# A change to a kernel

A Trainium2 kernel in Tile. Each change is traced through the code before it is run; then its result is given, and at the end why.

## The inputs

From the reference program:

~~~python
D_MODEL = 1024
BATCH = 1
SEQ = 2048
DEPTH = 1
N_META = 16
D_SSM = D_MODEL // 2
D_POOL = D_MODEL - D_SSM
SSM_GROUP = 16
SSM_GROUPS = D_SSM // SSM_GROUP
SSM_STATE = 64
POOL_WINDOWS = (2, 4, 8, 16)
POOL_GROUPS = len(POOL_WINDOWS)
POOL_GROUP_DIM = D_POOL // POOL_GROUPS
D_FF = ((8 * D_MODEL // 3 + 255) // 256) * 256
STEP_MIN = 1e-3
STEP_MAX = 1e-1
EPS = 1e-6
_first_inputs = first_inputs
_narrow_inputs = first_inputs
CHUNK = 64
D_MIX = D_MODEL
D_ATT = D_MIX // 2
N_ATT_HEADS = 8
ATT_HEAD_DIM = D_ATT // N_ATT_HEADS
LEFT_CHUNKS = 8
BAND = (LEFT_CHUNKS + 1) * CHUNK
REL_CLIP = 128
D_GLA_V = D_MIX - D_ATT
N_GLA_HEADS = 4
D_GLA_K = D_GLA_V // 2
GLA_HEAD_K = D_GLA_K // N_GLA_HEADS
GLA_HEAD_V = D_GLA_V // N_GLA_HEADS
GLA_LOW_RANK = 16
GLA_TAU = 16.0
D_PLE = 256
LN_EPS = 1e-5
RMS_EPS = 1e-6
DEEPNORM_ALPHA = (2.0 * DEPTH) ** 0.25
DEEPNORM_BETA = (8.0 * DEPTH) ** -0.25
D_IN_PROJ = 4 * D_ATT + 2 * D_GLA_K + 2 * D_GLA_V + GLA_LOW_RANK
def setup_inputs(seed=0):
    out = dict(first_inputs(seed))
    for name, value in second_inputs(seed + 1).items():
        if name != "x":
            out[name + "_2"] = value
    return out
def setup_inputs(seed=0):
    import zlib
    import numpy as np
    out = dict(_drawn_inputs(seed))
    spreads = {}
    factors = {}
    for name, (base, spread) in spreads.items():
        noise = np.random.default_rng([zlib.crc32(name.encode()), seed]).standard_normal(out[name].shape)
        drawn = base * np.exp(spread * noise) if base else spread * noise
        out[name] = __import__('jax').numpy.asarray(drawn.astype(out[name].dtype))
    for name, factor in factors.items():
        out[name] = (out[name] * factor).astype(out[name].dtype)
    return out
~~~

## The kernel

This version passes the check below. Parts that the changes do not touch are left out, as marked.

~~~python
from contextlib import ExitStack
import concourse.bass as bass
import concourse.tile as tile
from concourse import mybir
F32 = mybir.dt.float32
F32R = mybir.dt.float32r
I32 = mybir.dt.int32
AF = mybir.ActivationFunctionType
ALU = mybir.AluOpType
PSUM = bass.MemoryType.PSUM
D = 1024
KT = 8
# ... lines 13 to 15 left out
BLOCKS = ((0, 272), (272, 384), (656, 384), (1040, 384), (1424, 384), (1808, 256))
NBLK = len(BLOCKS)
NB = 384
T = 8
NCH = L // T
NCR = S // T
# ... lines 22 to 24 left out
NFF = 22
EPS = 1e-6
# ... lines 27 to 30 left out
class Build:
# ... lines 32 to 37 left out
    def ts(self, o, x, s1, op0, s2=None, op1=None, eng=None):
        kw = {} if op1 is None else {"op1": op1}
        (eng or self.dve).tensor_scalar(out=o, in0=x, scalar1=s1, scalar2=s2, op0=op0, **kw)
    def stt(self, o, x, s, y, op0, op1):
        return self.dve.scalar_tensor_tensor(out=o, in0=x, scalar=s, in1=y, op0=op0, op1=op1)
    def fn(self, o, x, func, **kw):
        return self.act.activation(out=o, in_=x, func=func, **kw)
    def load(self, o, i):
        self.nc.sync.dma_start(out=o, in_=i)
    def store(self, o, i):
        self.nc.scalar.dma_start(out=o, in_=i)
    def rstd(self, p, ps, n, scale, eps, name, bufs=1, keep=None):
        v = (keep or p).tile([128, n], F32, tag=name, name=name, bufs=bufs)
        self.ts(v, ps, scale, ALU.mult, eps, ALU.add)
        return self.rsqrt(p, v, n)
    def rsqrt(self, p, v, n):
        y = p.tile([128, n], F32, tag="rs_y", name="rs_y")
        self.fn(y, v, AF.Abs_reciprocal_sqrt)
        t = p.tile([128, n], F32, tag="rs_t", name="rs_t")
        self.tt(t, y, y, ALU.mult)
        self.stt(t, t, -0.5, v, ALU.mult, ALU.mult)
        self.stt(v, t, 1.5, y, ALU.add, ALU.mult)
        return v
    def load_raw(self, wp, src, shape, keep=None, eng=None):
        if keep is not None and keep is self.fin:
            raw = keep.tile(shape, F32, tag=f"wr{shape[1]}", name="wr", bufs=1)
        else:
            raw = wp.tile(shape, F32, tag="wr", name="wr", bufs=2)
        self.load(raw, src)
        return raw, wp, shape, keep, eng
    def split_w(self, raw, wp, shape, keep=None, eng=None):
# ... lines 69 to 74 left out
        bufs, n = wp.bufs, ""
# ... lines 76 to 83 left out
        hi = p.tile(shape, F32R, tag="wh" + n, name="wh", bufs=bufs)
        self.fn(hi, raw, AF.Copy)
        lo = p.tile(shape, F32R, tag="wl" + n, name="wl", bufs=bufs)
        self.tt(lo, raw, hi.bitcast(F32), ALU.subtract, eng=eng or self.pool)
# ... lines 88 to 90 left out
    def weights(self, stage):
        a, sh = self.a, [128, KT, 128]
        if stage == "out":
            for _ in range(3):
                for m in range(8):
                    yield a["w_out"][m], sh, None, None if m % 2 else self.dve
            return
        for _ in range(2):
            for j in range(NFF):
                yield a["w_down"][j], sh, None, None
        if stage == "down0":
            return
        for _ in range(2):
            for src, n in (("w_av", 256), ("w_in_2", 16), ("w_gv", 264), ("w_in_2", 20)):
                if src == "w_in_2":
                    for m in range(n - 16 and 16, n):
                        yield a[src][m], sh, None, None
                else:
                    for i in range(4):
                        yield a[src][i // 2, i % 2], [128, 4, n], None, None
        def gate(m, keep=None):
            yield a["w_ple_gate_2"][m], sh, keep, self.dve if m % 2 else None
            yield a["w_ple_2"][m], [128, 2, 128], keep, self.dve
        for b in range(4):
            for m in range(8):
                yield a["w_out_2"][m], sh, None, self.dve if m % 2 else None
                if b == 3 and m >= 3:
                    yield from gate(m, self.fin)
            for m in range(8 if b < 3 else 3):
                yield from gate(m)
    def get_w(self, ahead=1):
        def more():
            d = next(self.w_all, None)
            if d is not None:
                self.w_raw.append(self.load_raw(self.wp, *d))
            return bool(self.w_raw)
        while len(self.w_next) < 1 + ahead and (self.w_raw or more()):
            self.w_next.append(self.split_w(*self.w_raw.pop(0)))
        if not self.w_raw:
            more()
        return self.w_next.pop(0)
    def mm3(self, ps, hi, lo, xh, xl, first=True, last=True):
# ... lines 133 to 167 left out
    def phase_mix(self):
# ... lines 169 to 180 left out
        with ExitStack() as ctx:
            sp = self.sp = ctx.enter_context(tc.tile_pool(name="ssm", bufs=1))
            psx = self.psx = ctx.enter_context(tc.tile_pool(name="psx", bufs=2, space=PSUM))
            xp = ctx.enter_context(tc.tile_pool(name="xa", bufs=1, side="right"))
            wp = self.wpa = ctx.enter_context(tc.tile_pool(name="wpa", bufs=4, side="right"))
            psa = ctx.enter_context(tc.tile_pool(name="psa", bufs=4, space=PSUM, side="right"))
            self.rq = xp.tile([128, 16], F32, name="rq")
            self.rt = xp.tile([128, 17], F32, name="rt")
            self.dve.memset(self.rt, 1.0)
            with tc.tile_pool(name="sst", bufs=1) as self.st_:
                ws = []
                for b in range(NBLK):
# ... lines 193 to 200 left out
                    for m in range(4):
                        us.append(self.mix_u(b, m, ws[m], xh, xl, xp, psa))
                        next(us[m], None)
                        if m == 1:
                            self.mix_rstd(b, psa)
                            for u in us:
                                next(u, None)
# ... lines 208 to 213 left out
            self.sr = ctx.enter_context(tc.tile_pool(name="ssr", bufs=2))
            self.ssm_stat_setup()
            gen, self.ssm_n = self.ssm_all(), 0
            ws = [self.load_w(wp, a["w_in_v"][q], [128, KT, 128], eng=self.dve if q % 2 else None) for q in range(4)]
            todo, n, prev = [], 0, None
            for b in range(NBLK):
                xh, xl = self.mix_load(b, xp)
                for i, c in self.tiles_of(b):
                    vt = self.mix_v(i, c, ws, xh, xl, xp, psa)
                    if prev is not None:
                        todo.append(self.mix_pool(i, vt, prev, xp, psa))
                        if len(todo) > 1:
                            next(todo[-2], None)
                        if len(todo) > 2:
                            next(todo[-3], None)
                        if len(todo) > 3:
# ... lines 230 to 236 stand in the diff
                    next(t, None)
                todo.pop(0)
            for _ in gen:
                pass
            self.ssm_rstd()
    def tiles_of(self, b):
        t0, n = BLOCKS[b]
        out, c = [], 0
        if b == 0:
            out.append((0, slice(0, NMETA)))
            c = NMETA
        while c < n:
            out.append((1 + (t0 + c - NMETA) // 128, slice(c, c + 128)))
            c += 128
        return out
    def mix_bands(self, xp):
# ... lines 253 to 260 left out
        for m, w in enumerate(WINDOWS):
# ... lines 262 to 275 left out
        self.same = self.sr.tile([128, T, 16], F32, name="same", bufs=1)
# ... lines 277 to 282 left out
        ps = self.psx.tile([128, NCR], F32, tag="y", name="yst")
        self.pe.matmul(ps, lhsT=self.same.rearrange("p a b -> p (a b)"), rhs=self.yacc, start=True, stop=True)
# ... lines 285 to 298 left out
    def mix_load(self, b, xp):
        a, g1 = self.a, self.vec["norm1_g"]
        t0, n = BLOCKS[b]
        xv = a["x"].rearrange("(k p) t -> p k t", p=128)
        his, los = [], []
        for q in range(4):
            raw = xp.tile([128, 2, NB], F32, tag="xraw", name="xraw", bufs=3)[:, :, 0:n]
# ... lines 306 to 316 left out
    def mix_square(self, b, xp):
        t0 = BLOCKS[b][0]
# ... lines 319 to 324 left out
    def mix_rstd(self, b, psa):
        tiles = self.tiles_of(b)
        t0, n = BLOCKS[b]
# ... lines 328 to 331 left out
        ps = psa.tile([128, NB], F32, tag="acc", name="r1_ps")
# ... lines 333 to 338 left out
    def mix_u(self, b, m, w, xh, xl, xp, psa):
        hi, lo = w
        t0, n = BLOCKS[b]
        ps = psa.tile([128, NB], F32, tag="acc", name="acc")[:, 0:n]
# ... lines 343 to 351 left out
    def mix_v(self, i, c, ws, xh, xl, xp, psa):
        n = c.stop - c.start
        ps = psa.tile([128, 512], F32, tag="acc", name="acc")
        for k in range(KT):
# ... lines 356 to 359 left out
            self.pe.matmul(ps[0:n], lhsT=xl[k][:, c], rhs=hi, start=False, stop=(k == KT - 1))
# ... lines 361 to 363 left out
    def mix_pool(self, i, vt, prev, xp, psa):
        ps = psa.tile([128, 4, 128], F32, tag="acc", name="band_ps")
        for m in range(4):
            cs = slice(m * 128, m * 128 + 128)
# ... lines 368 to 370 left out
        pt = xp.tile([128, 4, 128], F32, tag="vp", name="vp", bufs=3)
        self.fn(pt, ps, AF.Copy)
        yield
        ps2 = psa.tile([128, 4, 128], F32, tag="acc", name="pw_ps")
# ... lines 375 to 378 left out
        t0 = (i - 1) * 128
        self.store(self.yp_d[:, t0:t0 + 128].rearrange("(m p) t -> p m t", p=128), yt)
        sq = self.wpa.tile([128, KT, 128], F32, tag="wr", name="vsq", bufs=2)[:, 0:4]
        self.fn(sq, yt, AF.Square)
# ... lines 383 to 395 stand in the diff
        def pt(name, shape=None):
            return sp.tile(shape or [128, G], F32, name=name)
        def tmp(name, shape=None, bufs=1):
            return self.st_.tile(shape or [128, G], F32, tag="tmp_" + name, name="tmp_" + name, bufs=bufs)
# ... lines 400 to 406 left out
        def exp_exact(o, x):
            k, r, p = tmp("k"), tmp("r"), tmp("p")
            ts(r, x, -87.0, ALU.max, 88.0, ALU.min)
            ts(k, r, 1.4426950408889634, ALU.mult, MAGIC, ALU.add)
            ts(k, k, MAGIC, ALU.subtract)
            stt(r, k, -0.693359375, r, ALU.mult, ALU.add)
            stt(r, k, 2.12194440e-4, r, ALU.mult, ALU.add)
            ts(p, r, 1.0 / 5040.0, ALU.mult)
            for c in (1.0 / 720.0, 1.0 / 120.0, 1.0 / 24.0, 1.0 / 6.0, 0.5, 1.0):
                stt(p, p, c, r, ALU.add, ALU.mult)
            ki = self.st_.tile([128, G], I32, tag="tmp_ki", name="tmp_ki")
            ts(k, k, 127.0, ALU.add, 8388608.0, ALU.mult)
            self.dve.tensor_copy(out=ki, in_=k)
            stt(o, p, 1.0, ki.bitcast(F32), ALU.add, ALU.mult)
# ... lines 421 to 510 left out
        for _ in range(3):
# ... lines 512 to 566 left out
    def sl(self, name, shape, bufs=2):
        return self.sp.tile(shape, F32, tag=name, name=name, bufs=bufs)
    def ssm_build(self, bt):
        psx, a, tl = self.psx, self.a, self.sl
# ... lines 571 to 588 left out
        ps = psx.tile([128, GB, 128], F32, tag="y", name="m1t_ps")
# ... lines 590 to 593 left out
        ps = psx.tile([16, GB, 128], F32, tag="y", name="k_ps")
# ... lines 595 to 625 left out
    def ssm_run(self, bt):
        psx, tt, pool = self.psx, self.tt, self.pool
        def tl(name, shape, bufs=2):
            return self.sr.tile(shape, F32, tag=name, name=name, bufs=bufs)
# ... lines 630 to 635 left out
        for g in range(GB):
# ... lines 637 to 663 left out
            sq = self.yacc if gi == 0 else tl("th", [128, NCR])
            self.fn(sq, YO[:, g], AF.Square)
            if gi:
                tt(self.yacc, self.yacc, sq, ALU.add, eng=pool)
            self.ssm_n += 1
            yield True
        self.store(self.by_group(self.ys_d, bt), YO)
    def split(self, o_hi, o_lo, x, eng=None):
        self.fn(o_hi, x, AF.Copy)
        self.tt(o_lo, x, o_hi.bitcast(F32), ALU.subtract, eng=eng or self.pool)
    def add_sq(self, s, x, first, eng=None):
        if first:
            self.fn(s, x, AF.Square)
            return
        t = self.tmp("sq", 2)
        self.fn(t, x, AF.Square)
        self.tt(s, s, t, ALU.add, eng=eng or self.pool)
    def total(self, s, psp=None, tag="st", bufs=1):
        if psp is None and self.ffn:
            tag, bufs = "ps", 8
        ps = (psp or self.ps).tile([128, 512], F32, tag=tag, name="st", bufs=bufs)
        hi = self.tp.tile([128, 512], F32R, tag="sq", name="sq", bufs=2)
        self.tot_n += 1
        lo = self.tp.tile([128, 512], F32R, tag="rr" if self.fp is not None and self.tot_n % 2 else "rs_t", name="sl")
        self.fn(hi, s, AF.Copy)
        self.tt(lo, s, hi.bitcast(F32), ALU.subtract)
        self.pe.matmul(ps, lhsT=self.ones_r, rhs=hi, start=True, stop=False)
        self.pe.matmul(ps, lhsT=self.ones_r, rhs=lo, start=False, stop=True)
        return ps
# ... lines 693 to 699 stand in the diff
            self.tp = ctx.enter_context(tc.tile_pool(name="tmp", bufs=1, side="right"))
            self.wp = ctx.enter_context(tc.tile_pool(name="wring", bufs=2, side="right"))
            self.xr = [x0, ctx.enter_context(tc.tile_pool(name="xring1", bufs=20, side="right"))]
            self.x_n = 0
            self.g2s = self.tp.tile([128, 4], F32, name="g2s")
            self.ts(self.g2s, self.vec["ssm_norm_g"], 0.5, ALU.mult)
            self.hb = self.tp.tile([128, KT], F32, name="hb")
            self.ts(self.hb, self.vec["b_ple_gate_2"], 0.5, ALU.mult)
            self.r2, self.acc = {}, {}
            self.w_all, self.w_raw, self.w_next = self.weights("out"), [], []
            with tc.tile_pool(name="ffn", bufs=1) as self.fp:
                self.xr.append(self.fp)
                with tc.tile_pool(name="psf", bufs=8, space=PSUM) as self.ps:
                    self.ffn = True
                    self.w_next.append(self.get_w(0))
                    self.xm = {b: [None] * KT for b in range(4)}
                    for part in (1, 0):
                        ins = [self.mix_in(b, part) for b in (0, 1)]
                        self.bg = ins
                        self.run_bg()
                        if part:
                            start = self.mix_start()
                    self.bg = [self.mix_in(b, part) for b in (2, 3) for part in (1, 0)]
# ... lines 723 to 730 stand in the diff
                        self.gu_half(half)
                        self.run_bg()
                        if half == 0:
                            self.bias_table()
                            self.bg = [self.gu_in(1)]
                        else:
# ... lines 737 to 749 stand in the diff
            self.ps_p = ctx.enter_context(tc.tile_pool(name="psp", bufs=2, space=PSUM))
            self.ps_v = ctx.enter_context(tc.tile_pool(name="psv", bufs=2, space=PSUM))
            with tc.tile_pool(name="att", bufs=1) as self.ap_, tc.tile_pool(name="gla", bufs=1) as self.gp, \
                    tc.tile_pool(name="pss", bufs=1, space=PSUM) as self.ps_s, \
                    tc.tile_pool(name="pst", bufs=2, space=PSUM) as self.ps_t:
# ... lines 755 to 773 left out
            with tc.tile_pool(name="fin", bufs=1) as self.fin, tc.tile_pool(name="psn", bufs=2, space=PSUM) as self.ps_n:
                self.out_block(3, xin)
    def x1(self, name, at=None):
# ... lines 777 to 784 left out
    def xtile(self, at=None):
        return self.x1("xh", at), self.x1("xl", at)
    def tmp(self, tag, bufs=1, name=None):
        return self.tp.tile([128, 512], F32, tag=tag, name=name or tag, bufs=bufs)
    def bg_step(self, n=1):
        while n and self.bg:
            if next(self.bg[0], None) is None:
                self.bg.pop(0)
            else:
                n -= 1
# ... lines 795 to 800 left out
    def mix_in(self, b, part):
        t0 = b * 512
# ... lines 803 to 809 left out
        for k in range(4):
            x = self.xtile()
            raw, f = self.tmp("raw", 4), self.tmp("t", 2)
            if part:
                self.load(raw, self.yp_d[k * 128:(k + 1) * 128, t0:t0 + 512])
                self.stt(f, raw, self.vec["pool_norm_g"][:, k:k + 1], r, ALU.mult, ALU.mult)
            else:
                self.load(by_t(raw), self.ys_d[k, :, :, t0 // T:t0 // T + 64].rearrange("t p c -> p t c"))
                self.stt(by_c(f), raw.rearrange("p (t c) -> p c t", t=T), self.g2s[:, k:k + 1],
# ... lines 819 to 823 left out
    def mix_mm(self, ps, w, b, part):
        ks = range(4 * part, 4 * part + 4)
        x = self.xm[b]
        self.mm3(ps, [w[0][:, k] for k in ks], [w[1][:, k] for k in ks], [x[k][0] for k in ks], [x[k][1] for k in ks],
                 first=part == 1, last=part == 0)
    def mix_ps(self):
        return self.ps.tile([128, 512], F32, tag="ps", name="mo", bufs=8)
    def mix_start(self):
        out = []
        for m in range(2):
            w = self.get_w(0 if m else 1)
            pss = [self.mix_ps() for _ in range(2)]
            for i in range(2):
# ... lines 837 to 845 stand in the diff
                for part in (1, 0)[m < len(start):]:
                    self.mix_mm(pss[i], w, b, part)
                c = slice(b * 512, b * 512 + 512)
                xr, h = self.tmp("raw", 4), self.tmp("t", 2)
                self.load(xr, a["x"][m * 128:(m + 1) * 128, NMETA + c.start:NMETA + c.stop])
# ... lines 851 to 863 stand in the diff
            t = self.fp.tile([128, 512], F32, tag="ls", name="r2", bufs=3)
            self.load(t, self.r2_d[2 * half + i:2 * half + i + 1].to_broadcast([128, 512]))
            r.append(t)
        self.xg = {p: [] for p in (1, 2, 6, 5, 7, 3, 4)}
        g = self.vec["norm2_g"]
        for k in range(4):
            x = {p: self.xtile() for p in self.xg}
            four = []
            for kk, i in ((k, 0), (k, 1), (k + 4, 0), (k + 4, 1)):
                t0 = half * 1024 + i * 512
                f = self.tmp("raw", 4)
                self.load(f, self.h1_d[kk * 128:(kk + 1) * 128, t0:t0 + 512])
                self.stt(f, f, g[:, kk:kk + 1], r[i], ALU.mult, ALU.mult)
                four.append(f)
            b11, b12, b21, b22 = four
            t1 = self.tmp("t", 2)
            self.tt(t1, b12, b11, ALU.subtract)
            self.halves(x[1], b11)
            self.halves(x[2], b21)
            self.tt(b11, b22, t1, ALU.subtract)
            self.halves(x[6], b11, self.pool)
            self.halves(x[5], t1)
            self.tt(b12, b22, b12, ALU.subtract)
            self.halves(x[7], b12)
            self.halves(x[3], b22, self.pool)
            self.tt(b21, b21, b11, ALU.subtract)
            self.halves(x[4], b21)
# ... lines 891 to 906 stand in the diff
            w[p] = (h[:, lo4], l_[:, lo4])
# ... lines 908 to 913 stand in the diff
        self.tt(s2, ru[:, hi4], ru[:, lo4], ALU.subtract)
        th = self.fp.tile([128, 4, 128], F32R, tag="wth", name="wth", bufs=1)
        tl = self.fp.tile([128, 4, 128], F32R, tag="wtl", name="wtl", bufs=1)
        self.halves((th, tl), s2)
        put(6, None, th, tl)
        self.tt(rg[:, lo4], rg[:, lo4], s2, ALU.add)
        self.tt(rg[:, hi4], rg[:, hi4], s2, ALU.subtract)
        yield 1
        sh = self.fp.tile([128, KT, 128], F32R, tag="wsh", name="wsh", bufs=1)
        sl = self.fp.tile([128, KT, 128], F32R, tag="wsl", name="wsl", bufs=1)
        self.halves((sh, sl), rg)
        put(5, 3, sh, sl)
        yield 1
# ... lines 927 to 935 stand in the diff
            x = self.xg[p]
            ks = range(4)
            for k in ks:
                for n, (l_, r_) in enumerate(((hi, 0), (hi, 1), (lo, 0))):
                    self.pe.matmul(ps, lhsT=l_[:, k], rhs=x[k][r_], start=(first and k == n == 0),
                                   stop=(k == 3 and n == 2), skip_group_check=True)
        def bank(name):
            return self.ps.tile([128, 512], F32, tag="ps", name=name, bufs=8)
        def gated(g):
            th = self.tmp("raw", 4)
            self.fn(th, g, AF.Tanh, scale=0.5)
# ... lines 947 to 953 stand in the diff
            w = self.gw
            nw = self.gu_w(j + 1) if j + 1 < NFF else iter(())
            pa, pb = bank("pa"), bank("pb")
            product(pa, 1, True, False)
            s1 = self.tmp("t", 2)
            self.fn(s1, pa, AF.Copy)
            product(pb, 2, True, True)
# ... lines 961 to 966 stand in the diff
            pc = bank("pc")
            product(pc, 5, True, False)
            p5 = self.tmp("raw", 4)
            self.fn(p5, pc, AF.Copy)
            next(nw, None)
            product(pa, 7, False, False)
            self.tt(p5, pa, p5, ALU.add)
            product(pc, 3, False, True)
# ... lines 975 to 1027 stand in the diff
        for i in range(2):
            xs = []
            for k in range(KT):
                n = 20 + i * 16 + 2 * k
                xs += self.load_x(self.h2_d, slice(i * 512, i * 512 + 512), k + 1, k, int(n % 36 >= 16))
                yield 1
            self.xs1.append(xs)
    def norm(self, b):
# ... lines 1036 to 1069 stand in the diff
        self.tt(sr, r, r, ALU.mult)
        self.tt(sr, sr, pv, ALU.mult)
# ... lines 1072 to 1085 stand in the diff
    def pump(self, n=1.0):
        self.credit = min(self.credit + n * self.rate, 3.0)
        while self.credit >= 1 and self.fill and self.fill[0][0] <= self.stage:
            self.credit -= 1
            self.advance()
    def advance(self):
        if next(self.fill[0][1], None) is None:
            self.fill.pop(0)
    def drain(self, block):
        while self.fill and not {("a", block), ("g", block)} <= self.made:
            self.advance()
    def both(self, x, nx, y, ny):
        c = 0
        while nx or ny:
            c += ny
            if nx and next(x, None) is None:
# ... lines 1102 to 1104 left out
            while c >= nx and ny:
                c -= nx
                if next(y, None) is None:
# ... lines 1108 to 1112 left out
    def mmp(self, ps, w, x):
        hi, lo = w
        for k in range(0, KT, 4):
            ks = range(k, k + 4)
            self.mm3(ps, [hi[:, j] for j in ks], [lo[:, j] for j in ks], [x[j][0] for j in ks], [x[j][1] for j in ks],
                     first=k == 0, last=k == 4)
            self.pump(0.5)
    def load_x(self, src, cols, n=KT, k0=0, at=None):
        xs = []
        for k in range(k0, n):
            raw = self.tmp("raw", 4)
            self.load(raw, src[k * 128:(k + 1) * 128, cols])
            x = self.xtile(at)
            self.fn(x[0], raw, AF.Copy)
            self.tt(x[1], raw, x[0].bitcast(F32), ALU.subtract)
            xs.append(x)
# ... lines 1129 to 1134 stand in the diff
            return self.slot([128, 512], F32, "ev")
        return self.tmp("s", 2) if self.ev_n % 4 < 2 else self.tmp("t", 2)
    def proj_half(self, half, part, xs):
        a = self.a
        t0 = half * 1024
        def tokens(src, n, done):
# ... lines 1141 to 1147 stand in the diff
                        whi, wlo = ws[k // 4]
                        xh, xl = x[k][0][:, c], x[k][1][:, c]
                        self.pe.matmul(pt, lhsT=xh, rhs=whi[:, k % 4], start=(k == 0), stop=False)
                        self.pe.matmul(pt, lhsT=xh, rhs=wlo[:, k % 4], start=False, stop=False)
                        self.pe.matmul(pt, lhsT=xl, rhs=whi[:, k % 4], start=False, stop=(k == KT - 1))
                    self.pump(0.5)
                    done(cb, t0 + t * 128, pt)
                    if half == part == 0:
                        self.bg_step()
        def put_v(cb, t, pt):
            o = self.evac().bitcast(F32R).rearrange("p (j e x d) -> p j e x d", j=2, e=2, x=2)
            pv = pt.rearrange("p (j e d) -> p j e d", j=2, e=2)
            for e in range(2):
                self.fn(o[:, :, e, e], pv[:, :, e], AF.Copy)
            for e in range(2):
                self.tt(o[:, :, e, 1 - e], pv[:, :, e], o[:, :, e, e].bitcast(F32), ALU.subtract)
            self.store(self.vh_d[t:t + 128, cb * 512:(cb + 1) * 512], o.rearrange("p j e x d -> p (j e x d)").bitcast(F32))
        def put_gv(cb, t, pt):
# ... lines 1166 to 1170 left out
            self.store(self.gv_d[t:t + 128, cb * 264:(cb + 1) * 264], o)
        if part == 0:
            tokens(a["w_av"], 256, put_v)
        for dst, tiles, scale in ((("q", 4, -0.125), ("k", 4, 1.0)),
                                  (("ag_d", 4, 1.0), ("gq_d", 2, 0.125), ("gk_d", 2, 1.0), ("gg_d", 4, 1.0)))[part]:
            if dst == "gg_d":
                tokens(a["w_gv"], 264, put_gv)
# ... lines 1178 to 1184 stand in the diff
                        hi, lo = (self.evac().bitcast(F32R) for _ in range(2))
                        self.fn(hi, pt, AF.Copy, scale=scale)
                        self.stt(lo, pt, scale, hi.bitcast(F32), ALU.mult, ALU.subtract)
                        self.store(getattr(self, dst + "h_d")[r, c], hi.bitcast(F32))
                        self.store(getattr(self, dst + "l_d")[r, c], lo.bitcast(F32))
                        if half == part == 0:
                            self.bg_step()
# ... lines 1192 to 1195 left out
                    else:
                        self.ts(o, pt, scale, ALU.mult)
                    self.store(getattr(self, dst)[r, c], o)
    def bias_table(self):
        for h in range(8):
            e = self.fp.tile([128, KT, 128], F32, tag="wru", name="e", bufs=2).rearrange("p a b -> p (a b)")
            self.load(e[:, 511:768], self.a["rel_rev"][:, h])
            self.ts(e[:, 511:768], e[:, 511:768], -1.0, ALU.mult)
            self.dve.tensor_copy(out=e[:, 0:511], in_=e[:, 511:512].to_broadcast([128, 511]))
            self.store(self.eb_d[:, h * 768:(h + 1) * 768], e[:, 0:768])
# ... lines 1206 to 1208 left out
        for pt in self.PT:
            self.pool.memset(pt[0].bitcast(F32)[:, 3], 0.0)
            self.pool.memset(pt[2].bitcast(F32)[:, 0], 0.0)
    def att_block(self, nb):
        p = self.ap_
        prev = None
        for pr in range(4):
            ao = p.tile([128, 512], F32, tag="ao", name="ao", bufs=2)
            for e in range(2):
                h = 2 * pr + e
                bias = p.tile([128, 640], F32, tag="bias", name="bias", bufs=2)
# ... lines 1220 to 1280 left out
    def att_turn(self, cur, ch):
# ... lines 1282 to 1286 left out
        tp = self.ps_t.tile([128, 4, 128], F32, tag="t", name="tp")
# ... lines 1288 to 1293 left out
    def att_out(self, cur):
        e, nb, i2, kt0, VH, ao, blocks, pr = cur
        p = self.ap_
        pv = self.ps_v.tile([128, 256], F32, tag="v", name="pv")
# ... lines 1298 to 1306 left out
        tmp = self.tmp("sq", 2)[:, 0:256]
# ... lines 1308 to 1387 left out
        self.fn(az, z, AF.Abs, bias=b)
        self.ts(mn, z, b, ALU.add, 0.0, ALU.min)
        self.fn(az, az, AF.Exp, scale=-1.0)
        self.fn(az, az, AF.Ln, bias=self.ones[:, 0:1])
# ... lines 1392 to 1395 left out
        self.fn(eL, Lc, AF.Exp, scale=1.0 / 16)
        self.fn(en, Lc, AF.Exp, scale=-1.0 / 16)
# ... lines 1398 to 1400 left out
        self.fn(ed, ed, AF.Exp, scale=1.0 / 16)
# ... lines 1402 to 1414 left out
        tt(kp, k, eL, ALU.mult, eng=self.pool)
        tt(ed, k, ed, ALU.mult, eng=self.pool)
        return en, kp, ed, dec, gv, tl("O", [128, 2, 256])
    def gla_inner(self, u, pr):
        kn, kp, kd, dec, gv, O = u
        cs = slice(pr * 128, pr * 128 + 128)
        tp = self.ps_t.tile([128, 2, 64], F32, tag="t", name="ktps")
# ... lines 1422 to 1425 left out
        at, kt = self.attm[pr % 2], self.ktp[pr % 2]
# ... lines 1427 to 1437 left out
        at, kt = x
# ... lines 1439 to 1460 left out
    def gla_norm(self, u, nb, hp):
        O = u[5]
        c0 = slice(nb * 256, (nb + 1) * 256)
        sq = self.tmp("sq", 2)
        self.fn(sq, O.rearrange("p a b -> p (a b)"), AF.Square)
        ps = self.total(sq, self.ps_v, "v", 2)
        rr = self.rstd(self.tp, ps, 512, 1.0 / 128, EPS, "rr")
# ... lines 1468 to 1471 left out
        self.fn(gt, gg, AF.Tanh, scale=0.5)
# ... lines 1473 to 1484 left out
    def out_block(self, b, xin, nxt=None):
        a, vec = self.a, self.vec
# ... lines 1487 to 1489 left out
        rr, xin, kept = [], None, []
# ... lines 1491 to 1533 left out
        pt = self.ps_p.tile([128, n], F32, tag="p", name="pg")
# ... lines 1535 to 1540 left out
        self.last = ia, self.stt(r, th, 0.5, r, ALU.mult, ALU.add)
    def last_gates(self, c, rr, pp, ws):
        N = 256
        norms = []
        tiles = [self.x1("res", 0).bitcast(F32) for _ in range(KT)]
        for m in range(3):
            self.out_gate(m, self.get_w(), self.get_w(), rr, pp, tiles[m], slice(0, 512))
        for part in range(2):
            cs = slice(part * N, part * N + N)
            res = [t[:, cs] for t in tiles]
            sz = self.fin.tile([128, N], F32, tag="sz", name="sz", bufs=1)
# ... lines 1552 to 1565 left out
        for _ in range(2):
            next(norms[1], None)
    def last_norm(self, cols, h, pm, N, last):
        vec, p = self.vec, self.fin
        mz = p.tile([128, N], F32, tag="mz", name="mz", bufs=1)
        self.ts(mz, pm, 1.0 / D, ALU.mult)
        pv = self.ps_n.tile([128, N], F32, tag="v", name="pv", bufs=2)
        for k in range(KT):
            self.tt(h[k], h[k], mz, ALU.subtract, eng=self.pool if k % 3 == 2 else self.dve)
            sq = p.tile([128, N], F32, tag="sq", name="sq", bufs=3)
            self.fn(sq, h[k], AF.Square)
            if not last and k < 7:
                if k:
                    self.tt(sv, sq0 if k == 1 else sv, sq, ALU.add, eng=self.pool)
                else:
                    sq0, sv = sq, p.tile([128, N], F32, tag="sv", name="sv", bufs=1)
# ... lines 1582 to 1592 left out
    def out_norm(self, b, h):
        vec = self.vec
        sz = self.tmp("s", 2)
# ... lines 1596 to 1598 left out
        ps = self.total(sz, self.ps_v, "v", 2)
        mz, sv = self.tmp("s", 2), self.tmp("s", 2)
# ... lines 1601 to 1605 left out
        ps = self.total(sv, self.ps_v, "v", 2)
# ... lines 1607 to 1612 left out
def layouts(i):
# ... lines 1614 to 1621 left out
    def w(m):
        K,N=m.shape
# ... lines 1624 to 1669 left out
~~~

## The check

Each version is built for the chip and then run in the instruction-level simulator with its race detector on. The run must end, and the outputs must be finite and agree with the reference within bounds. A version can fail by a data race, a semaphore race, a deadlock, NaN or inf, wrong values, a read of memory that it has not written, or a refusal by the build. The simulator fills memory that was never written with NaN and refuses most reads of bytes that still belong to an earlier tile. Tile gives a tile its slot at its first write; tiles of one tag take their slots in the order in which the code first writes them, while other ready work may be reordered; a deadlock over slots is found when the kernel is built. The race detector takes semaphore waits and drains, with what follows from them, as order. Queue order serves between TensorE's matmuls and transposes, except in the row-tile case below; on another engine it does not order a compute instruction's write after an earlier compute instruction's read, whatever the distance. It also counts as data races, when nothing orders them, two engines on one PSUM bank and 32-partition quadrant, reads included; two matmuls from different row tiles of one tiling mode into one bank and quadrant; and two Pool instructions in which different Q7 cores both read or both write the same 16 partitions, the cores being counted from each operand's start partition. A wait on an engine's compute instruction covers its earlier compute instructions. Most reads of SBUF or PSUM bytes last written under another tensor's name are refused, padding included.

## Change 1, to the kernel above

~~~diff
--- before.py
+++ after.py
@@ -230,7 +230,7 @@
                             next(todo.pop(0), None)
                     prev = vt
                     n += 1
-                    while n * 32 >= self.ssm_n * 17 and next(gen, None):
+                    while n * 27 >= self.ssm_n * 17 and next(gen, None):
                         pass
             while todo:
                 for t in todo:
@@ -383,13 +383,13 @@
         for n in (2, 1):
             self.tt(sq[:, 0:n], sq[:, 0:n], sq[:, n:2 * n], ALU.add, eng=self.pool)
         yield
-        ps3 = self.psx.tile([128, 1], F32, tag="y", name="vst")
+        ps3 = psa.tile([128, 1], F32, tag="acc", name="vst")
         self.pe.matmul(ps3, lhsT=sq[:, 0], rhs=self.ones[:, 0:1], start=True, stop=True)
         self.ts(self.rq[:, i - 1:i], ps3, 1.0 / 512.0, ALU.mult, EPS, ALU.add)
-        if i % 4 == 0:
-            v = self.rq[:, i - 4:i]
-            self.rsqrt(self.sr, v, 4)
-            self.store(self.ryp_d[:, t0 - 384:t0 + 128].rearrange("o (i p) -> p (o i)", p=128), v)
+        if i % 8 == 0:
+            v = self.rq[:, i - 8:i]
+            self.rsqrt(self.sr, v, 8)
+            self.store(self.ryp_d[:, t0 - 896:t0 + 128].rearrange("o (i p) -> p (o i)", p=128), v)
     def ssm_params(self):
         sp, a = self.sp, self.a
         tt, ts, stt = self.tt, self.ts, self.stt
@@ -693,7 +693,7 @@
     def phase_main(self):
         tc = self.tc
         self.tot_n, self.credit, self.rate, self.fill, self.todo, self.ev_n = 0, 0.0, 0.0, [], [], 0
-        self.bg, self.ffn, self.slot_n = [], False, 0
+        self.bg, self.ffn, self.slot_n, self.r2_todo = [], False, 0, []
         self.fp = self.fin = None
         with ExitStack() as ctx:
             x0 = ctx.enter_context(tc.tile_pool(name="xring0", bufs=16, side="right"))
@@ -723,8 +723,8 @@
                     self.mix_out((0, 1), start)
                     self.run_bg()
                     self.bg = [self.gu_in(0)]
-                    self.mix_out((2,), steps=1)
-                    self.mix_out((3,), steps=1, last=True)
+                    self.mix_out((2,), steps=(4,))
+                    self.mix_out((3,), steps=(3,), last=True)
                     self.run_bg()
                     for half in range(2):
                         self.bg = [self.norm(0), self.norm(1)] if half else []
@@ -737,13 +737,11 @@
                             self.bg = [self.proj_in_steps()]
                         self.down(half)
                         self.run_bg()
-                    self.ffn = False
-                with tc.tile_pool(name="psp0", bufs=4, space=PSUM) as self.ps_p, \
-                        tc.tile_pool(name="pst0", bufs=2, space=PSUM) as self.ps:
                     self.bg = [self.norm(2), self.norm(3)]
                     xs = self.xs1
                     self.proj_half(0, 0, xs)
                     self.run_bg()
+                    self.ffn = False
                 self.xr.pop()
             self.fp = None
             self.w2 = ctx.enter_context(tc.tile_pool(name="w2", bufs=1))
@@ -837,9 +835,10 @@
                 self.mix_mm(pss[i], w, i, 1)
             out.append((w, pss))
         return out
-    def mix_out(self, bs, start=(), steps=8, last=False):
+    def mix_out(self, bs, start=(), steps=range(8), last=False):
         a = self.a
-        ss = [self.fp.tile([128, 512], F32, tag="nh", name="ss", bufs=2) for _ in bs]
+        before, self.r2_todo = self.r2_todo, []
+        ss = [self.fp.tile([128, 512], F32, tag="hid", name="ss", bufs=2) for _ in bs]
         for m in range(8):
             w, pss = start[m] if m < len(start) else (self.get_w(), [self.mix_ps() for _ in bs])
             for i, b in enumerate(bs):
@@ -851,13 +850,19 @@
                 self.tt(h, pss[i], xr, ALU.add)
                 self.store(self.h1_d[m * 128:(m + 1) * 128, c], h)
                 self.add_sq(ss[i], h, m == 0)
-            if (m or not start) and m < steps:
+            if m == 2:
+                for x in before:
+                    self.mix_r2(*x)
+            if (m or not start) and m in steps:
                 self.bg_step()
+        self.r2_todo = list(zip(bs, ss))
         if last:
             self.gu_prime()
-        for i, b in enumerate(bs):
-            r = self.rstd(self.tp, self.total(ss[i]), 512, 1.0 / D, EPS, "rr")
-            self.store(self.r2_d[b:b + 1], r[0:1])
+            for _ in self.gw_steps:
+                pass
+    def mix_r2(self, b, ss):
+        r = self.rstd(self.tp, self.total(ss), 512, 1.0 / D, EPS, "rr")
+        self.store(self.r2_d[b:b + 1], r[0:1])
     def gu_in(self, half):
         r = []
         for i in range(2):
@@ -891,16 +896,15 @@
             for p in x:
                 self.xg[p].append(x[p])
             yield 1
-    def gu_raw(self, j):
-        g = self.wp.tile([128, KT, 128], F32, tag="wr", name="wr", bufs=2)
-        u = self.fp.tile([128, KT, 128], F32, tag="wru", name="wru", bufs=2)
-        self.load(g, self.a["w_gate"][j])
-        self.load(u, self.a["w_up"][j])
-        return g, u
+    def gu_load(self, j, up):
+        if up:
+            t = self.fp.tile([128, KT, 128], F32, tag="wru", name="wru", bufs=2)
+        else:
+            t = self.wp.tile([128, KT, 128], F32, tag="wr", name="wr", bufs=2)
+        self.load(t, self.a["w_up" if up else "w_gate"][j])
+        return t
     def gu_w(self, j):
-        rg, ru = self.gu_raws.pop(0)
-        if j + 1 < NFF:
-            self.gu_raws.append(self.gu_raw(j + 1))
+        rg, ru = self.gu_raws
         w = self.gw = {}
         lo4, hi4 = slice(0, 4), slice(4, 8)
         def put(p, q, h, l_):
@@ -908,6 +912,11 @@
             if q:
                 w[q] = (h[:, hi4], l_[:, hi4])
         put(1, 2, *self.split_in(rg, self.wp, [128, KT, 128], 2, "", None))
+        yield 1
+        if ru is None:
+            ru = self.gu_load(j, True)
+        if j + 1 < NFF:
+            self.gu_raws = [self.gu_load(j + 1, up) for up in (False, True)]
         self.tt(ru[:, lo4], rg[:, lo4], ru[:, lo4], ALU.subtract, eng=self.pool)
         yield 1
         s2 = self.tmp("sq", 2).rearrange("p (a b) -> p a b", a=4)
@@ -927,9 +936,9 @@
         put(7, 4, *self.split_in(ru, self.wp, [128, KT, 128], 2, "", None))
         yield 1
     def gu_prime(self):
-        self.gu_raws = [self.gu_raw(0)]
-        for _ in self.gu_w(0):
-            pass
+        self.gu_raws = [self.gu_load(0, False), None]
+        self.gw_steps = self.gu_w(0)
+        next(self.gw_steps)
     def gu_half(self, half):
         def product(ps, p, first, last):
             hi, lo = w[p]
@@ -947,7 +956,7 @@
             self.stt(th, th, 1.0, g, ALU.add, ALU.mult)
             return th
         def put(i, h):
-            x = self.fp.tile([128, 2, 512], F32R, tag="hid", name="hid", bufs=3)
+            x = self.fp.tile([128, 2, 512], F32R, tag="hid", name="hid", bufs=2)
             self.split(x[:, 0], x[:, 1], h)
             self.store(self.hid_d[2 * half + i, j], x.bitcast(F32))
         for j in range(NFF):
@@ -961,6 +970,13 @@
             self.tt(s1, pb, s1, ALU.add)
             h0 = gated(s1)
             next(nw, None)
+            next(nw, None)
+            if j == NFF - 1:
+                self.w_all = self.weights(f"down{half}")
+                self.w_next.append(self.get_w(0))
+                self.down_start(half)
+                self.fetch()
+                self.fetch()
             product(pa, 6, False, False)
             s2 = self.tmp("t", 2)
             self.fn(s2, pa, AF.Copy)
@@ -975,53 +991,80 @@
             self.tt(s2, pc, s2, ALU.add)
             h1 = gated(s2)
             next(nw, None)
+            if j == NFF - 1:
+                self.fetch()
+                self.fetch()
             self.tt(h1, h1, p5, ALU.mult)
             put(1, h1)
-            self.bg_step()
+            if j == 0 and self.r2_todo:
+                self.mix_r2(*self.r2_todo.pop())
+            if j % 2:
+                self.bg_step()
             product(pa, 4, False, True)
             self.tt(h0, pa, h0, ALU.mult)
             put(0, h0)
             next(nw, None)
             self.bg_step()
-            if j == NFF - 1:
-                self.w_all = self.weights(f"down{half}")
-                self.w_next.append(self.get_w(0))
     def slot(self, shape, dt, name):
-        tag, bufs = (("hid", 3), ("wru", 2), ("wsh", 1), ("hid", 3), ("wru", 2), ("wsl", 1), ("hid", 3))[self.slot_n % 7]
+        tag, bufs = (("wru", 2), ("wru", 2), ("wsh", 1), ("wsl", 1), ("hid", 2), ("hid", 2))[self.slot_n % 6]
         self.slot_n += 1
         return self.fp.tile(shape, dt, tag=tag, name=name, bufs=bufs)
+    def down_start(self, half):
+        self.order = []
+        for b in (2 * half, 2 * half + 1):
+            self.order += [(b, j, None) for j in range(NFF)] + [(b, None, q) for q in range(4)]
+        self.got = []
+    def fetch(self):
+        if self.order:
+            b, j, q = self.order.pop(0)
+            if q is None:
+                x = self.slot([128, 2, 512], F32R, "hin")
+                self.load(x.bitcast(F32), self.hid_d[b, j])
+            else:
+                x = self.slot([128, 2, 512], F32, "h1")
+                self.load(x, self.pair(self.h1_d, b, q))
+            self.got.append(x)
+    def pair(self, d, b, q):
+        return d[q * 256:(q + 1) * 256, b * 512:(b + 1) * 512].rearrange("(k p) t -> p k t", p=128)
     def down(self, half):
-        order = [(i, j) for i in range(2) for j in range(NFF)]
-        hid = []
-        def fetch():
-            if order:
-                i, j = order.pop(0)
-                x = self.slot([128, 2, 512], F32R, "hin")
-                self.load(x.bitcast(F32), self.hid_d[2 * half + i, j])
-                hid.append(x)
-        for _ in range(5):
-            fetch()
+        gf = self.vec["final_norm_g"]
+        self.fetch()
+        self.stats = []
         for i in range(2):
             b = 2 * half + i
-            c = slice(b * 512, b * 512 + 512)
             pss = []
             for j in range(NFF):
-                fetch()
-                x = hid.pop(0)
+                x = self.got.pop(0)
                 hi, lo = self.get_w()
                 for m in range(KT):
                     if j == 0:
                         pss.append(self.ps.tile([128, 512], F32, tag="ps", name="dn", bufs=8))
                     self.mm3(pss[m], [hi[:, m]], [lo[:, m]], [x[:, 0]], [x[:, 1]], first=j == 0, last=j == NFF - 1)
+                self.fetch()
                 if (j % 5 == 2) if half == 0 else i:
                     self.bg_step()
             if i and half == 0:
                 self.gu_prime()
-            for m in range(KT):
-                h = self.tmp("raw", 4)
-                self.load(h, self.h1_d[m * 128:(m + 1) * 128, c])
-                self.stt(h, pss[m], 0.5, h, ALU.mult, ALU.add)
-                self.store(self.h3_d[m * 128:(m + 1) * 128, c], h)
+            if i:
+                sq, sz = (self.fp.tile([128, 512], F32, tag="st2", name="st2", bufs=2) for _ in range(2))
+            else:
+                sq, sz = self.tmp("s", 2), self.tmp("s", 2)
+            for q in range(4):
+                x = self.got.pop(0)
+                for e in range(2):
+                    m = 2 * q + e
+                    self.stt(x[:, e], pss[m], 0.5, x[:, e], ALU.mult, ALU.add)
+                    self.add_sq(sq, x[:, e], m == 0)
+                    if m:
+                        self.stt(sz, x[:, e], gf[:, m:m + 1], sz, ALU.mult, ALU.add)
+                    else:
+                        self.ts(sz, x[:, e], gf[:, 0:1], ALU.mult)
+                self.store(self.pair(self.h3_d, b, q), x)
+                self.fetch()
+            self.stats.append((sq, sz))
+        if half == 0:
+            for _ in self.gw_steps:
+                pass
     def proj_in_steps(self):
         self.ffn, self.x_n, self.xs1 = False, 20, []
         self.ffn = True
@@ -1036,34 +1079,28 @@
         vec = self.vec
         gf = vec["final_norm_g"]
         c = slice(b * 512, b * 512 + 512)
-        def tile(k):
-            t = self.fp.tile([128, 512], F32, tag="nh", name="nh", bufs=2)
-            self.load(t, self.h3_d[k * 128:(k + 1) * 128, c])
-            return t
-        sq, sz = self.tmp("s", 2), self.tmp("s", 2)
-        for k in range(KT):
-            h = tile(k)
-            self.add_sq(sq, h, k == 0)
-            if k:
-                self.stt(sz, h, gf[:, k:k + 1], sz, ALU.mult, ALU.add)
-            else:
-                self.ts(sz, h, gf[:, 0:1], ALU.mult)
-            if k % 2:
-                yield 1
-        yield 1
-        yield 1
+        sq, sz = self.stats[b % 2]
+        def tiles(k):
+            out = []
+            for i in range(k, min(k + 2, KT)):
+                t = self.fp.tile([128, 512], F32, tag="nh", name="nh", bufs=2)
+                self.load(t, self.h3_d[i * 128:(i + 1) * 128, c])
+                out.append((i, t))
+            return out
         mt = self.fp.tile([128, 512], F32, tag="ls", name="mt", bufs=3)
         self.ts(mt, self.total(sz), 1.0 / D, ALU.mult)
         r = self.rstd(self.tp, self.total(sq), 512, 1.0 / D, EPS, "ls", 3, self.fp)
+        ts = tiles(0)
         yield 1
         sv = self.tmp("s", 2)
-        for k in range(KT):
-            z = tile(k)
-            self.stt(z, z, gf[:, k:k + 1], mt, ALU.mult, ALU.subtract)
-            self.add_sq(sv, z, k == 0)
-            if k % 2:
-                yield 1
-        yield 1
+        for k in range(0, KT, 2):
+            for i, z in ts:
+                self.stt(z, z, gf[:, i:i + 1], mt, ALU.mult, ALU.subtract)
+                self.add_sq(sv, z, i == 0)
+                self.store(self.h3_d[i * 128:(i + 1) * 128, c], z)
+            ts = tiles(k + 2)
+            yield 1
+        ts = tiles(0)
         yield 1
         pv = self.total(sv)
         sr = self.tmp("s", 2)
@@ -1072,14 +1109,13 @@
         s = self.rstd(self.tp, sr, 512, 1.0 / D, LN_EPS, "ls", 3, self.fp)
         self.tt(s, s, r, ALU.mult)
         yield 1
-        for k in range(KT):
-            z = tile(k)
-            self.stt(z, z, gf[:, k:k + 1], mt, ALU.mult, ALU.subtract)
-            self.stt(z, z, vec["ln_in_g_2"][:, k:k + 1], s, ALU.mult, ALU.mult)
-            self.fn(z, z, AF.Identity, bias=vec["ln_in_b_2"][:, k:k + 1])
-            self.store(self.h2_d[k * 128:(k + 1) * 128, c], z)
-            if k % 2:
-                yield 1
+        for k in range(0, KT, 2):
+            for i, z in ts:
+                self.stt(z, z, vec["ln_in_g_2"][:, i:i + 1], s, ALU.mult, ALU.mult)
+                self.fn(z, z, AF.Identity, bias=vec["ln_in_b_2"][:, i:i + 1])
+                self.store(self.h2_d[i * 128:(i + 1) * 128, c], z)
+            ts = tiles(k + 2)
+            yield 1
     def step(self):
         for g in self.todo.pop(0) if self.todo else ():
             next(g, None)
@@ -1129,6 +1165,10 @@
         return xs
     def proj_in(self, half):
         return [self.load_x(self.h2_d, slice(half * 1024 + i * 512, half * 1024 + i * 512 + 512)) for i in range(2)]
+    def bank(self, n, name):
+        if self.ffn:
+            return self.ps.tile([128, 512], F32, tag="ps", name=name, bufs=8)[:, 0:n]
+        return self.ps_p.tile([128, n], F32, tag="p", name=name)
     def evac(self):
         self.ev_n += 1
         if self.fp is not None:
@@ -1141,7 +1181,7 @@
             for cb in range(2):
                 ws = [self.get_w(), self.get_w(0)]
                 for t in range(8):
-                    pt = self.ps_p.tile([128, n], F32, tag="p", name="pv")
+                    pt = self.bank(n, "pv")
                     x = xs[t // 4]
                     c = slice((t % 4) * 128, (t % 4) * 128 + 128)
                     for k in range(KT):
@@ -1178,7 +1218,7 @@
             for m in range(tiles):
                 w = self.get_w()
                 for i in range(2):
-                    pt = self.ps_p.tile([128, 512], F32, tag="p", name="pt")
+                    pt = self.bank(512, "pt")
                     self.mmp(pt, w, xs[i])
                     r, c = slice(m * 128, m * 128 + 128), slice(t0 + i * 512, t0 + i * 512 + 512)
                     if dst in "qk":
~~~

### Trace

1. Hunks in the diff's order.
- `phase_mix`: the generator pacing ratio goes from 32 to 27.
- `mix_pool`: `ps3` moves from `psx` tag `y` to `psa` tag `acc`. The rsqrt and store run every 8 tiles, with offset `t0 - 896`.
- `phase_main`: `r2_todo` is added. The `steps` argument becomes a tuple. Pools `psp0` and `pst0` are removed, so the first `proj_half` uses the 8 `ps` banks through the new `bank`.
- `mix_out`: `ss` moves from tag `nh` (2 slots) to tag `hid` (2 slots). Its `total` moves into `mix_r2`, which runs at `m == 2` of the next call, or in `gu_half` at `j == 0`.
- `gu_raw` becomes `gu_load`. `gu_w` gets one more yield, and `gu_prime` becomes partial.
- `gu_half` `put`: `hid` goes from 3 slots to 2. Fetches start inside `j == NFF - 1`.
- `slot` rotates over 6 entries: `wru`, `wru`, `wsh`, `wsl`, `hid`, `hid`.
- `down`: h1 is loaded in pairs. Statistics are kept in `s` and in a new tag, `st2`.
- `norm`: it takes those statistics, stores z back to `h3_d` and reloads it.
- `proj_half`: both PSUM allocations go through `bank`.

2. Pacing. `while n * 27 >= self.ssm_n * 17 and next(gen, None)` only changes how far the generator advances. The later `for _ in gen: pass` finishes it, so nothing is lost.

3. `mix_pool` indices. There are 16 token tiles with i = 1..16. At i = 8, `rq[:, 0:8]` is used and t0 = 896, so the store covers columns 0:1024. At i = 16, t0 = 1920 and the columns are 1024:2048. `rq` has 16 columns, and every column is written by its own `ts` before the read. `ps3` is `[128, 1]` in one `acc` bank and is read by one `ts`, after which it is released. The indices agree.

4. `mix_out` slots, first call `mix_out((0, 1), start)`. `before` is `[]`. Two `ss` tiles of tag `hid` are made with `bufs=2`, and their first writes are `self.fn(s, x, AF.Square)` at m = 0. They fill both slots of the tag. At the end, `self.r2_todo = list(zip(bs, ss))` holds (0, ss0) and (1, ss1). The old lines `r = self.rstd(self.tp, self.total(ss[i]), ...)` are gone from this point, so neither tile has had its last reader yet.

5. Second call, `mix_out((2,), steps=(4,))`. `before` becomes the two pairs, and one new tile, ss2, carries tag `hid`. At m = 0, `self.add_sq(ss[i], h, m == 0)` makes the first write to ss2. Both `hid` slots belong to ss0 and ss1, so that write must wait for one to be released. The readers are in `if m == 2: for x in before: self.mix_r2(*x)`, two trips later in the code. Is this fatal, or can the scheduler move `mix_r2` ahead of the blocked write?

6. Following `mix_r2(0, ss0)`: `total` allocates `hi = self.tp.tile(..., tag="sq", bufs=2)` and then runs `self.fn(hi, s, AF.Copy)`, which is the first read of ss0 that could lead to its release. The tag `sq` in `self.tp` is also used by `add_sq`, through `t = self.tmp("sq", 2)`.
- m = 0: `first` is true and no `sq` tile is used. The write of ss2 is blocked.
- m = 1: `sq` tile A is written by Square. Its reader `self.tt(s, s, t, ALU.add)` needs ss2, which is unwritten. A stays held.
- m = 2: `add_sq` precedes the `if m == 2` block. `sq` tile B is written, and its reader needs ss2 too. B stays held.
- `mix_r2`: `hi` is the next `sq` tile, C. First writes of a tag go in code order, so C cannot pass A and B, and both slots are held.

7. The cycle: C waits for A's release; A's release waits for the add into ss2; that add waits for ss2's first write; ss2 waits for ss0 or ss1 to be released; ss0 waits for the copy into C, and ss1's `total` is later still and takes an `sq` tile after C. No reordering breaks this.

8. Could the `hid` tag have a third slot? Every printed use now says 2: `ss` with `bufs=2`, `put` with `bufs=2`, and `("hid", 2)` twice in `slot`. Could a background step consume ss0 earlier? `steps=(4,)` allows `bg_step` only at m = 4, and the queued generator is `gu_in(0)`, which never touches `ss`. Nothing else takes ss0 or ss1 from `before`. The cycle stands.

9. Third call, `mix_out((3,), steps=(3,), last=True)`: ss3 joins ss2, two live tiles, so the slot count alone would suffice there. ss3 is summed in `gu_half` at j = 0 after `put(1, h1)`. That `put` takes a slot freed by ss2, so only the second `put` could need ss3's, and it comes after `mix_r2`.

10. `gu_w` yields. The extra first yield is matched by a doubled `next(nw, None)` in `gu_half`, and `for _ in self.gw_steps` finishes the primed generator. With `ru` as None, `gu_load(j, True)` loads it before the subtraction reads it.

11. `slot` rotation. One half makes 2 × (22 + 4) = 52 fetches, and 52 mod 6 = 4. Unless unseen lines reset `slot_n`, half 1 (after 52 fetches) starts on `hid`, `hid` ahead of the last two `put` calls. Those puts would then need the first `down` matmuls to run early. That is a secondary risk met much later, and it is left open.

12. `norm` write-back. Each tile z is stored to `h3_d` and reloaded by `tiles` from the same DRAM region. Tile tracks that dependency, and the mean is subtracted once only. `proj_half` through `bank` slices a `ps` tile to n ≤ 264 or 512 columns, within one 2 KiB bank.

13. Weighing. The circular slot wait of steps 5 to 7 holds on every schedule and is met while the kernel is being built, before any value is computed. The expected failure is a deadlock over the `hid` and `sq` slots in `mix_out((2,), ...)`.

Verdict before the run: it deadlocks (chance of passing: 4 in 100).

### Result

The version deadlocked.

~~~text
DeadlockException: Deadlock detected!
Tile wru_6183 (needed by I-6184, InstDMACopy from kernel.py::46) is waiting for a slot of tag 'wru' (without tag= or offset=, a tile's tag is its name) of pool 'ffn' (bufs=2); all of that tag's slots are held by wru_6032, wru_6036.
Tile ss_5270 (needed by I-5307, InstActivation from kernel.py::44) is waiting for a slot of tag 'hid' of pool 'ffn' (bufs=2); all of that tag's slots are held by ss_4618, ss_4619.
Tile raw_5520 (needed by I-5521, InstDMACopy from kernel.py::46) is waiting for a slot of tag 'raw' (without tag= or offset=, a tile's tag is its name) of pool 'tmp' (bufs=4); all of that tag's slots are held by raw_5449, raw_5488, raw_5514, raw_5517.
Tile sq_5387 (needed by I-5389, InstActivation from kernel.py::44) is waiting for a slot of tag 'sq' (without tag= or offset=, a tile's tag is its name) of pool 'tmp' (bufs=2); all of that tag's slots are held by sq_5344, sq_5383.
Tile wh_5457 (needed by I-5458, InstActivation from kernel.py::44) is waiting for a slot of tag 'wh' (without tag= or offset=, a tile's tag is its name) of pool 'wring' (bufs=2); all of that tag's slots are held by wh_5347, wh_5418.
Tile wr_5549 (needed by I-5550, InstDMACopy from kernel.py::46) is waiting for a slot of tag 'wr' (without tag= or offset=, a tile's tag is its name) of pool 'wring' (bufs=2); all of that tag's slots are held by wr_5422, wr_5461.
If the tiles on a line above must be live at the same time, raise bufs= for their tag or give some of them another tag.
  line 1706, in kernel: with tile.TileContext(nc, schedule_with_timeline_sim=True) as tc:
~~~

## Trying a fix

Steps 4 to 7 found it: `ss_5270` is step 5's ss2, `ss_4618` and `ss_4619` are ss0 and ss1, and `sq_5387` is step 6's tile C behind `sq_5344` and `sq_5383`. The repair tried here supplies a third live sum while `mix_r2` stays at `m == 2`.

~~~diff
--- before.py
+++ after.py
@@ -839,5 +839,5 @@
         a = self.a
         before, self.r2_todo = self.r2_todo, []
-        ss = [self.fp.tile([128, 512], F32, tag="hid", name="ss", bufs=2) for _ in bs]
+        ss = [self.fp.tile([128, 512], F32, tag="nh" if start else "st2", name="ss", bufs=2) for _ in bs]
         for m in range(8):
             w, pss = start[m] if m < len(start) else (self.get_w(), [self.mix_ps() for _ in bs])
~~~

The first call fills the two `nh` slots; ss2 and ss3 take the two `st2` slots, so no first write waits for a delayed sum. Both tags already exist at this size, adding no space, and their later users come after `mix_r2`. In half 1 the fetches take both `hid` slots before the last puts, yet the first `down` matmuls need neither put, so that wait should end. Unseen lines and races hidden by the deadlock remain the risk. Chance of passing: 77 in 100.

The patched version passed the check.

The run confirms that with `nh` for the first pair and `st2` for ss2 and ss3 no slot cycle remains, and that nothing hidden behind it fails the check; it was not run on a chip. The patch cures the fault and gives up only the sharing of `hid`. Running `mix_r2` before the `m` loop would also break the cycle, but would give up the deferral to `m == 2`. The other hunks were run only together, so the pass does not judge them one by one.

## Why change 1 failed

The rule is the slot rule stated in The check: a tile gets its slot at its first write, and tiles of one tag are first written in code order. Later work may pass a blocked write, but not another first write of its own tag. In the earlier kernel the sums shared two `nh` slots, yet `total` ran at the end of the same call, so their last reads came before the next call's first write.

On a chip. The build stops while the instructions are being ordered, so no program exists and nothing reaches a chip.

The trace in hindsight. The forecast was right, and by the right cause: steps 5 to 7 decided it. Step 11's open doubt counts correctly (2 × 26 = 52 fetches, 52 mod 6 = 4), resting on unseen lines not resetting `slot_n`. The patched version keeps that rotation, and its build finds no deadlock there. Step 9 holds for the version as changed; in the patched version ss2 and ss3 use `st2`, so the `put` calls no longer share slots with them. The pacing, `rq` and `norm` changes of steps 2, 3 and 12 stand unchanged in the patched version.

To carry over. When a change defers the last read of a tile into a later call, check whether that call first writes tiles of the same tag before the deferred read, and whether the tag then has a slot left for them. Count too the slots of every scratch tag that the deferred read needs.
